# A change to a kernel

A Trainium2 kernel in raw Bass. Each change is traced through the code before it is run; then its result is given, and at the end why.

## The inputs

From the reference program:

~~~python
D_MODEL = 1024
BATCH = 1
SEQ = 512
DEPTH = 2
DEC_BATCH = 8
DEC_SEQ = 8
PAST_LEN = 1024
PAGE_SIZE = 128
HEAD_DIM = 64
SWA_WIDTH = D_MODEL // 2
N_Q_HEADS = SWA_WIDTH // HEAD_DIM
N_KV_HEADS = 2
Q_PER_KV = N_Q_HEADS // N_KV_HEADS
KV_WIDTH = N_KV_HEADS * HEAD_DIM
WINDOW = 128
ROPE_THETA = 500000.0
ROT_DIM = HEAD_DIM // 4
POOL_WINDOWS = (2, 4, 8, 16)
N_POOL_GROUPS = 4
POOL_WIDTH = D_MODEL // 4
POOL_GROUP = POOL_WIDTH // N_POOL_GROUPS
POOL_STATE = max(POOL_WINDOWS) - 1
N_MEM = 256
N_X_HEADS = 4
X_WIDTH = N_X_HEADS * HEAD_DIM
N_BRANCH = 3
IN_COLS = POOL_WIDTH + SWA_WIDTH + 2 * KV_WIDTH + X_WIDTH + N_BRANCH * D_MODEL
SPLITS = (POOL_WIDTH,
          POOL_WIDTH + SWA_WIDTH,
          POOL_WIDTH + SWA_WIDTH + KV_WIDTH,
          POOL_WIDTH + SWA_WIDTH + 2 * KV_WIDTH,
          POOL_WIDTH + SWA_WIDTH + 2 * KV_WIDTH + X_WIDTH)
D_FF = 256 * math.ceil(8 * D_MODEL / 3 / 256)
ALPHA = (2 * DEPTH) ** 0.25
BETA = (8 * DEPTH) ** -0.25
~~~

The reference program's inputs, by name, type and shape:

~~~text
x_prompt: float32 [1, 512, 1024]
x_sample: float32 [8, 8, 1024]
cache_swa_k: float32 [2, 8, 128, 2, 64]
cache_swa_v: float32 [2, 8, 128, 2, 64]
state_pool: float32 [2, 8, 15, 256]
cache_mem_k: float32 [2, 8, 256, 4, 64]
cache_mem_v: float32 [2, 8, 256, 4, 64]
mem_prompt: float32 [1, 256, 1024]
w_mem_k: float32 [2, 1024, 256]
w_mem_v: float32 [2, 1024, 256]
ffn1_w_gate: float32 [2, 1024, 2816]
ffn1_w_up: float32 [2, 1024, 2816]
ffn1_w_down: float32 [2, 2816, 1024]
ln1_g: float32 [2, 1024]
ln1_b: float32 [2, 1024]
w_in: float32 [2, 1024, 4352]
pool_mix: float32 [2, 4, 64, 64]
pool_scale: float32 [2, 256]
attn_sink: float32 [2, 8]
w_br_pool: float32 [2, 256, 1024]
w_br_swa: float32 [2, 512, 1024]
w_br_cross: float32 [2, 256, 1024]
w_o: float32 [2, 1024, 1024]
ln2_g: float32 [2, 1024]
ln2_b: float32 [2, 1024]
ffn2_w_gate: float32 [2, 1024, 2816]
ffn2_w_up: float32 [2, 1024, 2816]
ffn2_w_down: float32 [2, 2816, 1024]
ln3_g: float32 [2, 1024]
ln3_b: float32 [2, 1024]
~~~

## The kernel

This version passes the check below. Parts that the changes do not touch are left out, as marked.

~~~python
from contextlib import ExitStack
import concourse.bass as bass
from concourse import mybir
F32 = mybir.dt.float32
F32R = mybir.dt.float32r
ALU = mybir.AluOpType
ACT = mybir.ActivationFunctionType
AX = mybir.AxisListType
L = 2
P = 128
D = 1024
KC = D // P
T_PROMPT = 512
DEC_B, DEC_T = 8, 8
T = T_PROMPT + DEC_B * DEC_T
TH = T // 2
# ... lines 17 to 23 left out
N_GATE_EARLY = 12
ALPHA = (2 * 2) ** 0.25
LN_EPS = 1e-5
# ... lines 27 to 32 stand in the diff
Q_IN = 34
Q_GATES = 39
Q_MERGE = 45
Q_WO = 55
PAIRS = 93
# ... lines 38 to 64 left out
C_COS, C_SIN, C_ID, C_ROT, C_ONES = 0, T, 2 * T, 2 * T + P, 2 * T + 2 * P
# ... lines 66 to 75 left out
TMP = XP_P + DEC_B * XP_S
def build(nc, wblk, x0, mem0, cst_d, par_d, mks_d, mvs_d, kcs_d, vcs_d, sps_d,
          y_out, kT_out, v_out, poolp_out, pools_out, mk_out, mv_out, kc_out, vc_out):
    with ExitStack() as ctx:
        def sb(name, shape, dt=F32):
            return ctx.enter_context(nc.sbuf_tensor(name, [P] + shape, dt))
        def sem(name):
            return ctx.enter_context(nc.semaphore(name))
# ... lines 84 to 89 left out
        tmp = sb("tmp", [4, TMP])
# ... lines 91 to 93 left out
        eps = sb("eps", [1])
        prob1 = sb("prob1", [4 * 256])
# ... lines 96 to 116 left out
        parts = {}
        for name, n in (("q", 4 * T), ("k", T), ("v", 5 * P), ("xq", 2 * T), ("xpp", 2 * XP_P), ("xps", 2 * DEC_B * XP_S),
                        ("prob0", 4 * 256), ("pt", 2 * 512), ("qbd", DEC_B * 64), ("xbd", 2 * DEC_B * 32)):
            parts[name] = at(name, off, [n])
            off += (n * 4 + 31) // 32 * 32
        assert off <= MB + 2 * KC * T * 4
        q = parts["q"][:, :].rearrange("p (g t) -> p g t", g=4)
        k = parts["k"]
        v = parts["v"][:, :].rearrange("p (s c) -> p s c", s=5)
        xq = parts["xq"][:, :].rearrange("p (c t) -> p c t", c=2)
# ... lines 127 to 132 stand in the diff
        pair = [ctx.enter_context(nc.psum_tensor(f"pair{i}", [P, 2, 512], F32)) for i in range(2)]
        S = ctx.enter_context(nc.psum_tensor("S", [P, 2, 512], F32))
        TP = ctx.enter_context(nc.psum_tensor("TP", [P, 2, 512], F32))
        ident = cst[:, C_ID:C_ID + P]
        rot = cst[:, C_ROT:C_ROT + P]
        ones = cst[:, C_ONES:C_ONES + P]
        def halves(t):
            return t[:, :, 0:TH]
        def two(ap):
            return ap.rearrange("p (h t) -> p h t", h=2)
        cst_in, mem_in, x_in, par_in = sem("cst_in"), sem("mem_in"), sem("x_in"), sem("par_in")
        raw_in = [sem("raw_in0"), sem("raw_in1")]
        mem_out, memkv_in = sem("mem_out"), sem("memkv_in")
        caches_in, values_in, state_in = sem("caches_in"), sem("values_in"), sem("state_in")
        stored, final_out = sem("stored"), sem("final_out")
        w_hi, w_lo = sem("w_hi"), sem("w_lo")
        blk_done = sem("blk_done")
        pair_free = [sem("pair_free0"), sem("pair_free1")]
        s_free, t_free = sem("s_free"), sem("t_free")
        x_hi = sem("x_hi")
        x_lo, x_lo_p = sem("x_lo"), sem("x_lo_p")
        x_full = sem("x_full")
# ... lines 155 to 162 stand in the diff
        tr_done, pt_half, pv_done, y_hi = sem("tr_done"), sem("pt_half"), sem("pv_done"), sem("y_hi")
        diff_ready, mix_done = sem("diff_ready"), sem("mix_done")
        merge_sum, merge_hi, merge_ready = sem("merge_sum"), sem("merge_hi"), sem("merge_ready")
        small_set = sem("small_set")
        block = ctx.enter_context(nc.Block())
        def pq(l, off):
            return l * PAIRS + (PAIR_MEM + off)
        def n_use(l, off):
            return l * USES + (U_MEM + off)
        def s_count(l, name):
# ... lines 173 to 182 stand in the diff
                return x_lo_p, l * (6 * m) + (n * 2 * m + h * m + BY_POOL.index(c) + 1)
            m = len(BY_DVE)
            return x_lo, l * (6 * m) + (n * 2 * m + h * m + BY_DVE.index(c) + 1)
# ... lines 186 to 193 stand in the diff
            return MERGED.index(mm)
        def score_view(t, kind):
            if kind == "swa_sample":
                if t is S:
# ... lines 198 to 226 left out
        def _(sp):
# ... lines 228 to 249 left out
            with sp.Fori(0, L) as l:
# ... lines 251 to 255 left out
                sp.wait_ge(x_full, x_full_count(l, 0))
# ... lines 257 to 296 left out
            sp.wait_ge(x_full, x_full_count(L, 0))
# ... lines 298 to 301 left out
        def _(act):
            act.sem_inc(pair_free[0], 1)
            act.sem_inc(pair_free[1], 1)
            act.sem_inc(s_free, 1)
            act.sem_inc(t_free, 1)
            act.sem_inc(x_full, 1)
            def round_w(qq, s, first=False):
                act.wait_ge(raw_in[s], (qq + 1) * 16)
                if not first:
                    act.wait_ge(blk_done, qq * 2 + s - 1)
                nc.scalar.activation(wh[:, s, :], raw[:, s, :], ACT.Copy).then_inc(w_hi, 1)
# ... lines 313 to 318 left out
            for h in range(2):
                for c in range(KC):
                    nc.scalar.activation(xh[:, c, half(h)], x[:, c, half(h)], ACT.Copy).then_inc(x_hi, 1)
            with act.Fori(0, L) as l:
                for what in range(2):
                    for s in range(2):
                        b = l * 4 + (2 * what + s)
                        act.wait_ge(blk_done, b + 1)
                        dst = mtmp[:, bass.ds(l, 1), :].rearrange("p o n -> p (o n)")
                        src = pair[s][:, 0, 0:N_MEM]
# ... lines 329 to 331 left out
                            nc.scalar.activation(
                                dst[:, 2 * N_MEM:].rearrange("p (j f) -> p j f", j=2)[:, :, s * P:(s + 1) * P],
                                src.rearrange("p (j f) -> p j f", j=2), ACT.Copy).then_inc(pair_free[s], 1)
# ... lines 335 to 340 stand in the diff
                    qq = pq(l, Q_GU[f]) + j
                    u = n_use(l, U_GU[f]) + j
                    act.wait_ge(blk_done, qq * 2 + 1)
                    act.wait_ge(pair_free[1], u + 1)
                    nc.scalar.activation(two(tmp[:, 0, 0:T]), halves(pair[0]), ACT.Silu).then_inc(pair_free[0], 1)
                    round_w(qq + 1, 0)
# ... lines 347 to 370 stand in the diff
                        b = par[:, P_LN + 16 * n + 8 + c:P_LN + 16 * n + 8 + c + 1]
                        last = nc.scalar.activation(xh[:, c, half(h)], x[:, c, half(h)], ACT.Identity, bias=b)
                        if c in BY_POOL:
# ... lines 374 to 379 stand in the diff
                layer_norm(l, 0, pq(l, Q_IN))
                prime(ACT.Exp)
                def in_blk(off, s):
                    act.wait_ge(blk_done, pq(l, Q_IN + off) * 2 + s + 1)
# ... lines 384 to 392 left out
                nc.scalar.activation(v[0:64, 4, :], pair[1][0:64, 1, 0:P], ACT.Copy).then_inc(pair_free[1], 1)
                round_w(pq(l, Q_IN + 3), 1)
                for c in range(2):
                    in_blk(3, c)
                    nc.scalar.activation(two(xq[:, c, :]), halves(pair[c]), ACT.Copy, scale=HD ** -0.5).then_inc(pair_free[c], 1)
                    round_w(pq(l, Q_IN + 4), c)
                def softmax_exp(i):
# ... lines 400 to 405 left out
                    for j in range(2 * na):
                        last = nc.scalar.activation(dst[:, j // 2, j % 2, f:], src[:, j // 2, j % 2, f:], ACT.Exp,
                                                    bias=small[:, j:j + 1], accum_out=small[:, 8 + j:9 + j])
                    if kind in ("cross", "cross_sample"):
                        last.then_inc(s_free, 1)
                        act.drain().then_inc(exp_done, 1)
                    else:
                        nc.scalar.activation(small[:, 16:20], small[:, 4:8], ACT.Exp).then_inc(exp_done, 1)
                def copy_pt(i):
                    kind = GROUPS[i][0]
                    act.wait_ge(tr_done, l * NG + i + 1)
                    if kind == "swa_sample":
                        nc.scalar.activation(pt[:, 0:512], TP[:, 0, :], ACT.Copy)
                        nc.scalar.activation(pt[0:64, 512:1024], TP[0:64, 1, :], ACT.Copy).then_inc(t_free, 1)
                    elif kind == "cross_sample":
                        nc.scalar.activation(pt[:, 0:512], TP[:, 0, :], ACT.Copy).then_inc(t_free, 1)
                    elif first_key(GROUPS[i]):
                        nc.scalar.activation(pt[:, 512:1024], TP[:, 1, :], ACT.Copy).then_inc(t_free, 1)
                    else:
                        nc.scalar.activation(pt[:, :].rearrange("p (a n) -> p a n", a=2), TP[:, :, :], ACT.Copy).then_inc(t_free, 1)
# ... lines 426 to 430 left out
                def pool_hi(c):
                    act.wait_ge(mix_done, l * 2 + c + 1)
                    nc.scalar.activation(two(yh[:, c, :]), halves(S), ACT.Copy, scale=par[:, P_SCALE + c:P_SCALE + c + 1]).then_inc(y_hi, 1)
                softmax_exp(0)
                for i in range(NG):
# ... lines 436 to 448 left out
                    else:
                        gi = i - 2
                        act.wait_ge(blk_done, pq(l, Q_GATES) * 2 + gi + 1)
# ... lines 452 to 456 left out
                with act.Fori(0, 2) as i:
                    for n, (what, mm) in enumerate(MERGE_STEPS):
                        qq = pq(l, Q_MERGE + n // 2) + i * 5
                        act.wait_ge(blk_done, qq * 2 + n % 2 + 1)
                        if what < 3:
                            m_old = i * 2 + (mm - 4)
                            act.wait_ge(merge_sum, l * 8 + i * 4 + (mm - 4) + 1)
                            nc.scalar.activation(two(gates[:, bass.ds((m_old * 3 + what) * T, T)]), halves(pair[n % 2]),
                                                 ACT.Tanh, scale=0.5).then_inc(pair_free[n % 2], 1)
                            round_w(qq + 1, n % 2)
                        else:
                            round_w(qq + 1, n % 2)
                            act.wait_ge(merge_sum, l * 8 + i * 4 + merge_order(mm) + 1)
# ... lines 470 to 478 stand in the diff
        @block.vector
        def _(dve):
            def rest_w(qq, s):
                dve.wait_ge(w_hi, qq * 2 + s + 1)
                nc.vector.tensor_tensor(wl[:, s, :], raw[:, s, :], wh[:, s, :].bitcast(F32), ALU.subtract).then_inc(w_lo, 1)
            nc.vector.memset(eps[:, :], LN_EPS)
# ... lines 485 to 487 left out
            nc.vector.tensor_tensor(meml[:, :, :], mem[:, :, :], memh[:, :, :].bitcast(F32), ALU.subtract).then_inc(mem_ready, 1)
            for s in range(2):
                rest_w(0, s)
            for h in range(2):
                for c in BY_DVE:
                    dve.wait_ge(x_hi, x_hi_count(0, 0, h, c))
                    nc.vector.tensor_tensor(xl[:, c, half(h)], x[:, c, half(h)], xh[:, c, half(h)].bitcast(F32),
                                            ALU.subtract).then_inc(x_lo, 1)
# ... lines 496 to 508 stand in the diff
                    qq = pq(l, Q_GU[f]) + j
                    u = n_use(l, U_GU[f]) + j
                    rest_w(qq + 1, 0)
                    dve.drain()
                    dve.wait_ge(blk_done, qq * 2 + 2)
                    dve.wait_ge(pair_free[0], u + 2)
                    nc.vector.scalar_tensor_tensor(out=two(tmp[:, 1, 0:T]), in0=two(tmp[:, 0, 0:T]), scalar=0.5,
                                                   in1=halves(pair[1]), op0=ALU.mult, op1=ALU.mult).then_inc(pair_free[1], 1)
                    rest_w(qq + 1, 1)
# ... lines 518 to 582 stand in the diff
                nc.vector.memset(qbd, 0.0)
                nc.vector.memset(xbd, 0.0)
                def rope(i):
                    dst = q[:, i, :] if i < 4 else k[:, :]
                    dve.drain()
                    dve.wait_ge(rot_done, l * 5 + i + 1)
                    nc.vector.tensor_tensor(dst, tmp[:, i % 2, 0:T], cst[:, C_COS:C_COS + T], ALU.mult)
                    nc.vector.tensor_tensor(two(prob[0][:, 0:T]), two(cst[:, C_SIN:C_SIN + T]), halves(S), ALU.mult).then_inc(s_free, 1)
                    dve.drain()
                    nc.vector.tensor_tensor(dst, dst, prob[0][:, 0:T], ALU.add).then_inc(rope_done, 1)
# ... lines 593 to 613 left out
                def softmax_max(i):
# ... lines 615 to 618 left out
                    if kind == "swa":
# ... lines 620 to 622 left out
                        last.then_inc(s_free, 1)
                    elif kind == "swa_sample":
# ... lines 625 to 629 left out
                        last.then_inc(s_free, 1)
                    masked = kind in ("swa", "swa_sample")
                    if masked:
                        dve.drain()
# ... lines 634 to 637 left out
                    if masked:
                        dve.drain()
                        if kind == "swa":
                            kv = GROUPS[i][2]
                            nc.vector.tensor_tensor(small[:, 0:4], small[:, 0:4], small[:, 32 + 4 * kv:36 + 4 * kv], ALU.min)
                            dve.drain()
# ... lines 644 to 650 left out
                def softmax_div(i):
# ... lines 652 to 655 left out
                    if kind in ("swa", "swa_sample"):
                        nc.vector.tensor_tensor(small[:, 8:12], small[:, 8:12], small[:, 16:20], ALU.add)
                        dve.drain()
                    nc.vector.reciprocal(small[:, 20:20 + nj], small[:, 8:8 + nj])
                    dve.drain()
# ... lines 661 to 667 left out
                def out_lo(i):
# ... lines 669 to 671 left out
                    last.then_inc(t_free, 1)
                def pool_lo(c):
                    dve.wait_ge(y_hi, l * (NG + 2) + 4 + 2 * c + 1)
                    nc.vector.scalar_tensor_tensor(out=two(yl[:, c, :]), in0=halves(S), scalar=par[:, P_SCALE + c:P_SCALE + c + 1],
                                                   in1=two(yh[:, c, :]).bitcast(F32), op0=ALU.mult, op1=ALU.subtract).then_inc(s_free, 1)
# ... lines 677 to 687 left out
                with dve.Fori(0, 2) as i:
                    for n, (what, mm) in enumerate(MERGE_STEPS):
                        qq = pq(l, Q_MERGE + n // 2) + i * 5
                        rest_w(qq + 1, n % 2)
                        if what == 3:
# ... lines 693 to 696 left out
                            dve.wait_ge(blk_done, qq * 2 + n % 2 + 1)
# ... lines 698 to 702 left out
                            for (b, ps, freed), out in zip(((2, pair[n % 2], pair_free[n % 2]), (0, S, s_free), (1, TP, t_free)), part):
                                g = gates[:, bass.ds((gslot + b) * T, T)]
                                nc.vector.scalar_tensor_tensor(out=two(out), in0=two(g), scalar=1.0, in1=halves(ps),
                                                               op0=ALU.add, op1=ALU.mult).then_inc(freed, 1)
                            dve.drain()
                            nc.vector.tensor_tensor(acc, acc, part[1], ALU.add)
                            dve.drain()
                            nc.vector.tensor_tensor(acc, acc, part[2], ALU.add).then_inc(merge_sum, 1)
# ... lines 711 to 727 stand in the diff
                for h in range(2):
                    for c in BY_POOL:
                        pool.wait_ge(x_hi, x_hi_count(l, n + 1, h, c))
                        nc.gpsimd.tensor_tensor(xl[:, c, half(h)], x[:, c, half(h)], xh[:, c, half(h)].bitcast(F32),
                                                ALU.subtract).then_inc(x_lo_p, 1)
                for h in range(2):
                    for c in BY_DVE:
                        b = par[:, P_LN + 16 * n + 8 + c:P_LN + 16 * n + 8 + c + 1]
# ... lines 736 to 741 stand in the diff
                            tmp[:, t, XP_P:TMP].rearrange("p (b t) -> p b t", b=DEC_B))
                src = (xpp[:, c, :].unsqueeze(1), xps[:, c, :, :])
# ... lines 744 to 746 left out
                for step in range(2 if c == 0 else 4):
# ... lines 748 to 752 left out
                    pool.drain()
# ... lines 754 to 756 left out
            for h in range(2):
                for c in BY_POOL:
                    pool.wait_ge(x_hi, x_hi_count(0, 0, h, c))
                    nc.gpsimd.tensor_tensor(xl[:, c, half(h)], x[:, c, half(h)], xh[:, c, half(h)].bitcast(F32),
# ... lines 761 to 766 stand in the diff
                pool.wait_ge(state_in, l * 32 + 32)
                for c in range(2):
                    pool.wait_ge(pair_free[c], n_use(l, U_IN + 4) + 2)
                    bufs = windows(c, 2, 3)
                    dp = tmp[:, c, 0:T_PROMPT]
                    ds_ = tmp[:, c, T_PROMPT:T].rearrange("p (b t) -> p b t", b=DEC_B)
# ... lines 773 to 778 left out
                    pool.drain()
                    for h in range(2):
                        a = slice(h * 64, h * 64 + 64)
                        wp, _ = bufs[h]
                        nc.gpsimd.tensor_tensor(dp[a, 0:16], wp[a, 0, POOL_STATE:POOL_STATE + 16],
                                                cst[a, C_TAB + 16 * c:C_TAB + 16 * c + 16], ALU.mult)
                    pool.drain()
# ... lines 786 to 792 stand in the diff
            def mm3(out, wt, xt, kk, nk, halves=(0, 1)):
                for h in halves:
                    nc.tensor.matmul(out(h), wt[0], xt[0](h), start=(kk == 0), stop=False)
                for h in halves:
                    nc.tensor.matmul(out(h), wt[0], xt[1](h), start=False, stop=False)
                for h in halves:
                    last = nc.tensor.matmul(out(h), wt[1], xt[0](h), start=False, stop=(kk == nk - 1))
# ... lines 800 to 808 left out
            def project(l, qq, s, u, halfway=None):
# ... lines 810 to 814 left out
                last.then_inc(blk_done, 1)
            def project_first(l, n, qq, u):
                begin(qq, 0, u)
                begin(qq, 1, u)
                for h in range(2):
                    for c in range(KC):
                        pe.wait_ge(*x_split(l, n, h, c))
                        for s in range(2):
                            last = mm3(lambda h: pair[s][:, h, 0:TH], wt(s, c), (xs(xh, c), xs(xl, c)), c, KC, (h,))
                            if h == 1 and c == KC - 1:
                                last.then_inc(blk_done, 1)
            pe.wait_ge(mem_ready, 1)
            with pe.Fori(0, L) as l:
                for s in range(2):
# ... lines 829 to 832 left out
                    last.then_inc(blk_done, 1)
                for s in range(2):
                    begin(l * 2 + 1, s, l * 2 + 1)
                    for j in range(2):
                        js = slice(j * P, (j + 1) * P)
                        for c in range(KC):
                            w2 = wt(s, c)
# ... lines 840 to 857 stand in the diff
                        if h == 0:
                            begin(qq, s, u)
                        for c in range(tiles):
# ... lines 861 to 873 stand in the diff
                    for s in range(2):
# ... lines 875 to 881 stand in the diff
                        begin(qq, nb % 2)
                        pe.wait_ge(h_split, l * (2 * FC) + (f * FC + min(8 * n + 8, FC)))
                        if n == 0:
# ... lines 885 to 893 stand in the diff
                down(3, 1, range(1))
                finish_halves(l, 2 * f, pq(l, Q_DOWN[f] + 11),
                              [(1, 8, hidden, 8, FC, None), (1, 6, hidden, 16, FC, None)])
            pe.wait_ge(cst_in, 16)
            with pe.Fori(0, L) as l:
                ffn(l, 0)
                def rotate(i):
                    pe.wait_ge(pair_free[i % 2], n_use(l, U_IN + i // 2) + 2)
                    pe.wait_ge(s_free, s_count(l, ("rot", i)) + 1)
# ... lines 903 to 905 left out
                def scores(i):
                    g = GROUPS[i]
                    pe.wait_ge(s_free, s_count(l, ("scores", i)) + 1)
# ... lines 909 to 939 left out
                def transposes(i):
                    g = GROUPS[i]
                    pe.wait_ge(prob_ready, l * NG + i + 1)
                    pe.wait_ge(t_free, t_count(l, ("tr", i)) + 1)
# ... lines 944 to 1017 left out
                last.then_inc(blk_done, 1)
# ... lines 1019 to 1035 left out
                with pe.Fori(0, 2) as i:
                    for n, (what, mm) in enumerate(MERGE_STEPS):
# ... lines 1038 to 1046 left out
                        for dst, tiles in (pool, cross, swa) if n == 0 else (cross, pool, swa):
                            if n == 0 and dst is pair[s]:
                                pe.wait_ge(t_free, t_count(l, ("pv", NG - 1)) + 2)
                            if dst is S:
                                pe.wait_ge(s_free, l * NS + (S_USE[("merge", o)] + 1) + i * 4)
                            if dst is TP:
                                pe.wait_ge(t_free, l * NT + (T_USE[("merge", o)] + 1) + i * 4)
                            for j, c in enumerate(tiles):
                                last = mm3(lambda h: dst[:, h, 0:TH], wt(s, c), (xs(yh, c), xs(yl, c)), j, len(tiles))
                        last.then_inc(blk_done, 1)
# ... lines 1057 to 1060 left out
                for s, n in turns:
                    if n == 0:
                        begin(pq(l, Q_WO), s, n_use(l, U_WO))
                    if s == 0:
                        pe.wait_ge(merge_ready, l * 8 + n + 1)
# ... lines 1066 to 1075 stand in the diff
                              [(s, KC, merged, 0, KC, n_use(l, U_WO + 3)) for s in range(2)])
                ffn(l, 1)
def _tiles(w, cols, np):
    return w[:, cols].reshape(-1, P, P).transpose(1, 0, 2).reshape(P, -1)
def pack_weights(a, np):
    perm = np.array([(kv * 4 + g) * HD + d for g in range(4) for kv in range(2) for d in range(HD)])
    blocks = []
# ... lines 1083 to 1208 left out
~~~

## The check

Each version is built for the chip and then run in the instruction-level simulator with its race detector on. The run must end, and the outputs must be finite and agree with the reference within bounds. A version can fail by a data race, a semaphore race, a deadlock, NaN or inf, wrong values, a read of memory that it has not written, or a refusal by the build. The simulator fills memory that was never written with NaN and refuses most reads of bytes that still belong to an earlier tile.

## Change 1, to the kernel above

~~~diff
--- before.py
+++ after.py
@@ -27,6 +27,8 @@
 NEG = -1.0e30
 BY_POOL = (1, 3, 5, 6)
 BY_DVE = tuple(c for c in range(KC) if c not in BY_POOL)
+TAIL = ((7,), (6, 7), (7,))
+N_SUMMED = sum(KC - len(t) for t in TAIL)
 PAIR_MEM = 4
 Q_GU = {0: 0, 1: 59}
 Q_DOWN = {0: 22, 1: 81}
@@ -127,6 +129,7 @@
         xpp = parts["xpp"][:, :].rearrange("p (c t) -> p c t", c=2)
         xps = parts["xps"][:, :].rearrange("p (c b t) -> p c b t", c=2, b=DEC_B)
         pt = parts["pt"]
+        offset_sq = prob1
         prob = [parts["prob0"], prob1]
         qbd = parts["qbd"][:, :].rearrange("p (b r) -> p b r", b=DEC_B)
         xbd = parts["xbd"][:, :].rearrange("p (c b r) -> p c b r", c=2, b=DEC_B)
@@ -155,8 +158,13 @@
         mem_hi, mem_ready = sem("mem_hi"), sem("mem_ready")
         h_hi, h_split = sem("h_hi"), sem("h_split")
         half_done = sem("half_done")
-        sum_ready, mean_done, cent = sem("sum_ready"), sem("mean_done"), sem("cent")
-        sq_ready, sq_used, std_ready, normed = sem("sq_ready"), sem("sq_used"), sem("std_ready"), sem("normed")
+        first_ready, pivot_done = sem("first_ready"), sem("pivot_done")
+        shifted, sq_ready, summed = sem("shifted"), sem("sq_ready"), sem("summed")
+        tail_ready, tail_sq = sem("tail_ready"), sem("tail_sq")
+        mean_done, var_done = sem("mean_done"), sem("var_done")
+        offset_ready = sem("offset_ready")
+        var_ready, std_ready = sem("var_ready"), sem("std_ready")
+        normed = sem("normed")
         qraw_ready, rot_done, rope_done = sem("qraw_ready"), sem("rot_done"), sem("rope_done")
         qbd_ready, xbd_ready = sem("qbd_ready"), sem("xbd_ready")
         scores_done, max_ready, exp_done, prob_ready = sem("scores_done"), sem("max_ready"), sem("exp_done"), sem("prob_ready")
@@ -173,10 +181,15 @@
             return l * NS + S_USE[name]
         def t_count(l, name):
             return l * NT + T_USE[name]
+        VAR1_AT = 3
         def x_hi_count(l, n, h, c):
             return l * (3 * 2 * KC) + (n * 2 * KC + h * KC + c + 1)
         def norm_count(l, n, h, c):
             return l * (3 * 2 * KC) + (n * 2 * KC + h * KC + c + 1)
+        def chunk_count(l, n, m):
+            return l * N_SUMMED + (sum(KC - len(TAIL[j]) for j in range(n)) + 1) + m
+        def half_count(l, n, h):
+            return l * 6 + (2 * n + h + 1)
         def x_split(l, n, h, c):
             if c in BY_POOL:
                 m = len(BY_POOL)
@@ -186,8 +199,8 @@
         def x_full_count(l, n):
             m = 2 * len(BY_DVE)
             return l * (3 * m) + (n * m + 1)
-        def squares(h, c):
-            return tmp[:, c % 2, half(c // 2 % 2)]
+        def squares(m):
+            return tmp[:, (1, 3)[m % 2], 0:T]
         def half(h):
             return slice(h * TH, (h + 1) * TH)
         def merge_order(mm):
@@ -335,6 +348,12 @@
                         round_w(l * 2 + (what + 1), s)
             def prime(function):
                 nc.scalar.activation(small[:, 60:61], small[:, 61:62], function)
+            def square(l, n, m, odd, wait=True):
+                act.wait_ge(shifted, chunk_count(l, n, m))
+                if wait:
+                    act.wait_ge(summed, chunk_count(l, n, m) - 2)
+                xm = x[:, bass.ds(m, 1), :].rearrange("p o t -> p (o t)")
+                nc.scalar.activation(squares(odd), xm, ACT.Square).then_inc(sq_ready, 1)
             def ffn(l, f):
                 prime(ACT.Silu)
                 with act.Fori(0, FC) as j:
@@ -347,24 +366,40 @@
                     round_w(qq + 1, 1)
                     act.wait_ge(pair_free[1], u + 2)
                     nc.scalar.activation(Hh[:, bass.ds(j * T, T)], tmp[:, 1, 0:T], ACT.Copy).then_inc(h_hi, 1)
-                with act.Fori(0, 11) as i:
-                    for s in range(2):
-                        round_w(pq(l, Q_DOWN[f]) + i + 1, s)
+                def down(i, steps, peeled):
+                    for nb in steps:
+                        round_w(pq(l, Q_DOWN[f] + nb // 2) + i * 3 + 1, nb % 2)
+                        if nb == 1 and peeled != 0:
+                            square(l, 2 * f, i * 2 - 1, 1)
+                        if nb == 4:
+                            square(l, 2 * f, i * 2, 0, wait=peeled != 0)
+                down(0, range(6), 0)
+                with act.Fori(1, 3) as i:
+                    down(i, range(6), None)
+                down(3, range(4), 3)
+                square(l, 2 * f, 6, 0)
             def layer_norm(l, n, nxt):
                 prime(ACT.Sqrt)
-                for h in range(2):
-                    for c in range(KC):
-                        act.wait_ge(cent, norm_count(l, n, h, c))
-                        if h == 1 or c >= 4:
-                            act.wait_ge(sq_used, norm_count(l, n, h, c - 4))
-                        nc.scalar.activation(squares(h, c), x[:, c, half(h)], ACT.Square).then_inc(sq_ready, 1)
-                        if h == 0 and c == 3:
-                            round_w(nxt, 0)
+                def tail_squares(h):
                     if h == 0:
-                        round_w(nxt, 1)
-                    act.wait_ge(sq_used, norm_count(l, n, h, KC - 1))
-                    nc.scalar.activation(tmp[:, 3, half(h)], S[:, h, 0:TH], ACT.Sqrt,
-                                         bias=eps[:, 0:1]).then_inc((std_ready, s_free)[h], 1)
+                        act.wait_ge(summed, chunk_count(l, n, 5))
+                    act.wait_ge(tail_ready, half_count(l, n, h))
+                    for m in TAIL[n]:
+                        last = nc.scalar.activation(squares(m)[:, half(h)], x[:, m, half(h)], ACT.Square)
+                    last.then_inc(tail_sq, 1)
+                def offset_square(h):
+                    act.wait_ge(mean_done, half_count(l, n, h))
+                    nc.scalar.activation(offset_sq[:, half(h)], TP[:, h, 0:TH], ACT.Square).then_inc(offset_ready, 1)
+                def std(h):
+                    act.wait_ge(var_ready, half_count(l, n, h))
+                    nc.scalar.activation(tmp[:, 3, half(h)], tmp[:, 3, half(h)], ACT.Sqrt, bias=eps[:, 0:1]).then_inc(std_ready, 1)
+                tail_squares(0)
+                offset_square(0)
+                round_w(nxt, 0)
+                std(0)
+                round_w(nxt, 1)
+                tail_squares(1)
+                offset_square(1)
                 for h in range(2):
                     for c in range(KC):
                         act.wait_ge(normed, norm_count(l, n, h, c))
@@ -374,6 +409,8 @@
                             act.drain()
                             last = nc.scalar.activation(x[:, c, half(h)], x[:, c, half(h)], ACT.Identity, bias=b)
                         last.then_inc(x_hi, 1)
+                        if h == 0 and c == VAR1_AT:
+                            std(1)
             with act.Fori(0, L) as l:
                 ffn(l, 0)
                 act.wait_ge(par_in, l * 16 + 16)
@@ -470,9 +507,12 @@
                             m = i * 2 + mm
                             nc.scalar.activation(mgh[:, bass.ds(m * T, T)], tmp[:, merge_order(mm) % 2, 0:T],
                                                  ACT.Copy).then_inc(merge_hi, 1)
-                with act.Fori(0, 3) as i:
-                    for s in range(2):
-                        round_w(pq(l, Q_WO) + i + 1, s)
+                for b in range(6):
+                    round_w(pq(l, Q_WO + 1 + b // 2), b % 2)
+                    if b >= 2:
+                        square(l, 1, b - 2, b % 2, wait=b >= 4)
+                square(l, 1, 4, 0)
+                square(l, 1, 5, 1)
                 layer_norm(l, 1, pq(l, Q_GU[1]))
                 ffn(l, 1)
                 layer_norm(l, 2, pq(l, PAIRS))
@@ -496,13 +536,23 @@
             with dve.Fori(1, PAIR_MEM + 1) as i:
                 for s in range(2):
                     rest_w(i, s)
-            def add_residual(m, s, x_whole):
-                xm = x[:, bass.ds(m, 1), :].rearrange("p o t -> p (o t)")
-                dve.wait_ge(x_full, x_whole)
-                nc.vector.scalar_tensor_tensor(out=two(xm), in0=two(xm), scalar=ALPHA, in1=halves(pair[s]),
+            def chunk(m):
+                return x[:, bass.ds(m, 1), :].rearrange("p o t -> p (o t)")
+            def add_residual(l, n, m, s, first=False):
+                dve.wait_ge(x_full, x_full_count(l, n))
+                nc.vector.scalar_tensor_tensor(out=two(chunk(m)), in0=two(chunk(m)), scalar=ALPHA, in1=halves(pair[s]),
                                                op0=ALU.mult, op1=ALU.add).then_inc(pair_free[s], 1)
-                dve.drain()
-                nc.vector.tensor_tensor(tmp[:, 2, 0:T], tmp[:, 2, 0:T], xm, ALU.add)
+                d = dve.drain()
+                if first:
+                    d.then_inc(first_ready, 1)
+            def shift(l, n, m, first=False):
+                if first:
+                    dve.wait_ge(pivot_done, l * 3 + (n + 1))
+                nc.vector.scalar_tensor_tensor(out=two(chunk(m)), in0=halves(TP), scalar=-float(KC), in1=two(chunk(m)),
+                                               op0=ALU.mult, op1=ALU.add).then_inc(shifted, 1)
+            def zero_sums():
+                nc.vector.memset(tmp[:, 2, 0:T], 0.0)
+                nc.vector.memset(tmp[:, 0, 0:T], 0.0)
                 dve.drain()
             def ffn(l, f):
                 with dve.Fori(0, FC) as j:
@@ -518,65 +568,89 @@
                     dve.wait_ge(h_hi, l * (2 * FC) + (f * FC + 1) + j)
                     hj = bass.ds(j * T, T)
                     nc.vector.tensor_tensor(Hl[:, hj], tmp[:, 1, 0:T], Hh[:, hj].bitcast(F32), ALU.subtract).then_inc(h_split, 1)
-                nc.vector.memset(tmp[:, 2, 0:T], 0.0)
-                dve.drain()
-                def down(i, steps):
-                    for n in steps:
-                        qq = pq(l, Q_DOWN[f] + n // 2) + i * 3
-                        rest_w(qq + 1, n % 2)
-                        if n % 3 == 2:
-                            dve.wait_ge(blk_done, qq * 2 + n % 2 + 1)
-                            add_residual(i * 2 + n // 3, n // 3, x_full_count(l, 2 * f))
-                with dve.Fori(0, 3) as i:
+                zero_sums()
+                def down(i, steps, peeled=None):
+                    for nb in steps:
+                        qq = pq(l, Q_DOWN[f] + nb // 2) + i * 3
+                        rest_w(qq + 1, nb % 2)
+                        if nb == 3 and peeled == 0:
+                            shift(l, 2 * f, 0, first=True)
+                        if nb % 3 == 2:
+                            m = i * 2 + nb // 3
+                            dve.wait_ge(blk_done, qq * 2 + nb % 2 + 1)
+                            first = peeled == 0 and nb == 2
+                            add_residual(l, 2 * f, m, nb // 3, first)
+                            if not first:
+                                shift(l, 2 * f, m)
+                down(0, range(6), 0)
+                with dve.Fori(1, 3) as i:
                     down(i, range(6))
                 down(3, range(4))
             def layer_norm(l, n, nxt, tail):
-                def residual(h):
-                    for m, s in tail:
+                parts = list(zip(TAIL[n], tail))
+                def finish_sum(h):
+                    for m, s in parts:
                         xm = x[:, m, half(h)]
                         last = nc.vector.scalar_tensor_tensor(out=xm, in0=xm, scalar=ALPHA, in1=pair[s][:, h, 0:TH],
                                                               op0=ALU.mult, op1=ALU.add)
                         if h == 1:
                             last.then_inc(pair_free[s], 1)
-                        dve.drain()
-                        nc.vector.tensor_tensor(tmp[:, 2, half(h)], tmp[:, 2, half(h)], xm, ALU.add)
-                    dve.drain().then_inc(sum_ready, 1)
-                def center(h):
-                    dve.wait_ge(mean_done, l * 6 + (2 * n + h + 1))
-                    for c in range(KC):
-                        nc.vector.tensor_tensor(x[:, c, half(h)], x[:, c, half(h)], TP[:, h, 0:TH], ALU.subtract).then_inc(cent, 1)
+                    dve.drain()
+                    for m, s in parts:
+                        xm = x[:, m, half(h)]
+                        last = nc.vector.scalar_tensor_tensor(out=xm, in0=TP[:, h, 0:TH], scalar=-float(KC), in1=xm,
+                                                              op0=ALU.mult, op1=ALU.add)
+                    last.then_inc(tail_ready, 1)
+                def center(h, chunks):
+                    for c in chunks:
+                        last = nc.vector.tensor_tensor(x[:, c, half(h)], x[:, c, half(h)], TP[:, h, 0:TH], ALU.subtract)
+                    return last
+                def variance(h):
+                    dve.wait_ge(var_done, half_count(l, n, h))
+                    nc.vector.tensor_tensor(tmp[:, 3, half(h)], S[:, h, 0:TH], offset_sq[:, half(h)], ALU.subtract)
+                    d = dve.drain()
+                    d.then_inc(var_ready, 1)
+                    if h == 1:
+                        dve.drain().then_inc(s_free, 1)
                 def scale(h):
-                    nc.vector.reciprocal(tmp[:, 3, half(h)], tmp[:, 3, half(h)])
-                    dve.drain()
                     for c in range(KC + 1):
                         if c < KC:
                             g = par[:, P_LN + 16 * n + c:P_LN + 16 * n + c + 1]
                             xc = x[:, c, half(h)]
                             nc.vector.scalar_tensor_tensor(out=xc, in0=xc, scalar=g, in1=tmp[:, 3, half(h)],
                                                            op0=ALU.mult, op1=ALU.mult).then_inc(normed, 1)
+                        if h == 0 and c == VAR1_AT:
+                            variance(1)
                         if c - 1 in BY_DVE:
                             b = par[:, P_LN + 16 * n + 8 + c - 1:P_LN + 16 * n + 8 + c]
                             dve.wait_ge(x_hi, x_hi_count(l, n + 1, h, c - 1))
                             nc.vector.scalar_tensor_tensor(out=xl[:, c - 1, half(h)], in0=x[:, c - 1, half(h)], scalar=b,
                                                            in1=xh[:, c - 1, half(h)].bitcast(F32), op0=ALU.add,
                                                            op1=ALU.subtract).then_inc(x_lo, 1)
+                def reciprocal(h):
+                    dve.wait_ge(std_ready, half_count(l, n, h))
+                    nc.vector.reciprocal(tmp[:, 3, half(h)], tmp[:, 3, half(h)])
+                    dve.drain()
                 dve.wait_ge(half_done, l * 3 + (n + 1))
-                residual(0)
-                center(0)
+                finish_sum(0)
+                dve.wait_ge(offset_ready, half_count(l, n, 0))
+                center(0, range(3))
+                variance(0)
+                center(0, range(3, KC))
                 rest_w(nxt, 0)
+                reciprocal(0)
                 dve.wait_ge(blk_done, nxt * 2)
-                residual(1)
-                center(1)
-                dve.drain().then_inc(t_free, 1)
+                finish_sum(1)
                 rest_w(nxt, 1)
-                dve.wait_ge(std_ready, l * 3 + (n + 1))
                 scale(0)
-                dve.wait_ge(s_free, s_count(l, f"var{n}") + 2)
+                dve.wait_ge(offset_ready, half_count(l, n, 1))
+                center(1, range(KC)).then_inc(t_free, 1)
+                reciprocal(1)
                 scale(1)
             with dve.Fori(0, L) as l:
                 ffn(l, 0)
                 dve.wait_ge(par_in, l * 16 + 16)
-                layer_norm(l, 0, pq(l, Q_IN), [(7, 1)])
+                layer_norm(l, 0, pq(l, Q_IN), (1,))
                 nc.vector.tensor_scalar(par[:, P_SCALE:P_SCALE + 2], par[:, P_SCALE:P_SCALE + 2], 0.5, None, ALU.mult)
                 nc.vector.tensor_scalar(small[:, 32:41], par[:, P_SINK:P_SINK + 9], -1.0, None, ALU.mult)
                 nc.vector.memset(xpp[:, :, 0:POOL_STATE], 0.0)
@@ -711,17 +785,18 @@
                             dve.wait_ge(merge_hi, l * 8 + i * 4 + o + 1)
                             mt = bass.ds(m * T, T)
                             nc.vector.tensor_tensor(mgl[:, mt], acc, mgh[:, mt].bitcast(F32), ALU.subtract).then_inc(merge_ready, 1)
-                nc.vector.memset(tmp[:, 2, 0:T], 0.0)
-                dve.drain()
-                with dve.Fori(0, 3) as i:
-                    for s in range(2):
-                        qq = pq(l, Q_WO) + i
-                        rest_w(qq + 1, s)
-                        dve.wait_ge(blk_done, qq * 2 + s + 1)
-                        add_residual(i * 2 + s, s, x_full_count(l, 1))
-                layer_norm(l, 1, pq(l, Q_GU[1]), [(6, 0), (7, 1)])
+                zero_sums()
+                for m in range(6):
+                    rest_w(pq(l, Q_WO + 1 + m // 2), m % 2)
+                    dve.wait_ge(blk_done, pq(l, Q_WO + m // 2) * 2 + m % 2 + 1)
+                    add_residual(l, 1, m, m % 2, first=m == 0)
+                    if m == 1:
+                        shift(l, 1, 0, first=True)
+                    if m > 0:
+                        shift(l, 1, m)
+                layer_norm(l, 1, pq(l, Q_GU[1]), (0, 1))
                 ffn(l, 1)
-                layer_norm(l, 2, pq(l, PAIRS), [(7, 1)])
+                layer_norm(l, 2, pq(l, PAIRS), (1,))
         @block.gpsimd
         def _(pool):
             def finish_norm(l, n):
@@ -736,6 +811,13 @@
                         pool.wait_ge(*x_split(l, n + 1, h, c))
                         nc.gpsimd.tensor_tensor(x[:, c, half(h)], x[:, c, half(h)], b.to_broadcast([P, TH]),
                                                 ALU.add).then_inc(x_full, 1)
+            def sums(l, n):
+                for m in range(KC - len(TAIL[n])):
+                    pool.drain()
+                    pool.wait_ge(shifted, chunk_count(l, n, m))
+                    nc.gpsimd.tensor_tensor(tmp[:, 2, 0:T], tmp[:, 2, 0:T], x[:, m, :], ALU.add)
+                    pool.wait_ge(sq_ready, chunk_count(l, n, m))
+                    nc.gpsimd.tensor_tensor(tmp[:, 0, 0:T], tmp[:, 0, 0:T], squares(m), ALU.add).then_inc(summed, 1)
             def windows(c, t0, t1):
                 def view(t):
                     return (tmp[:, t, 0:XP_P].unsqueeze(1),
@@ -761,6 +843,7 @@
                                             ALU.subtract).then_inc(x_lo_p, 1)
             pool.wait_ge(cst_in, 16)
             with pool.Fori(0, L) as l:
+                sums(l, 0)
                 pool.wait_ge(par_in, l * 16 + 16)
                 finish_norm(l, 0)
                 pool.wait_ge(rope_done, l * 5 + 5)
@@ -786,7 +869,9 @@
                     nc.gpsimd.tensor_tensor(dp, dp, xpp[:, c, POOL_STATE:XP_P], ALU.subtract)
                     nc.gpsimd.tensor_tensor(ds_, ds_, xps[:, c, :, POOL_STATE:XP_S], ALU.subtract)
                     pool.drain().then_inc(diff_ready, 1)
+                sums(l, 1)
                 finish_norm(l, 1)
+                sums(l, 2)
                 finish_norm(l, 2)
         @block.tensor
         def _(pe):
@@ -840,18 +925,27 @@
                             last = mm3(lambda h: pair[s][:, 0, js], (memh[:, c, js], meml[:, c, js]),
                                        (lambda h: w2[0], lambda h: w2[1]), c, KC, (0,))
                     last.then_inc(blk_done, 1)
+            def pivot(l, n):
+                pe.wait_ge(first_ready, l * 3 + (n + 1))
+                pe.wait_ge(t_free, t_count(l, f"mean{n}") + 1)
+                for h in range(2):
+                    last = nc.tensor.matmul(TP[:, h, 0:TH], ones, x[:, 0, half(h)], start=True, stop=True)
+                last.then_inc(pivot_done, 1)
             def mean(l, n, h):
-                pe.wait_ge(sum_ready, l * 6 + (2 * n + h + 1))
-                if h == 0:
-                    pe.wait_ge(t_free, t_count(l, f"mean{n}") + 1)
-                nc.tensor.matmul(TP[:, h, 0:TH], ones, tmp[:, 2, half(h)], start=True, stop=True).then_inc(mean_done, 1)
-            def variance(l, n, h):
+                pe.wait_ge(summed, chunk_count(l, n, KC - len(TAIL[n]) - 1))
+                pe.wait_ge(tail_ready, half_count(l, n, h))
+                nc.tensor.matmul(TP[:, h, 0:TH], ones, tmp[:, 2, half(h)], start=True, stop=False)
+                for m in TAIL[n]:
+                    last = nc.tensor.matmul(TP[:, h, 0:TH], ones, x[:, m, half(h)], start=False, stop=(m == KC - 1))
+                last.then_inc(mean_done, 1)
+            def mean_square(l, n, h):
                 if h == 0:
                     pe.wait_ge(s_free, s_count(l, f"var{n}") + 1)
-                for c in range(KC):
-                    pe.wait_ge(sq_ready, norm_count(l, n, h, c))
-                    nc.tensor.matmul(S[:, h, 0:TH], ones, squares(h, c), start=(c == 0),
-                                     stop=(c == KC - 1)).then_inc(sq_used, 1)
+                pe.wait_ge(tail_sq, half_count(l, n, h))
+                nc.tensor.matmul(S[:, h, 0:TH], ones, tmp[:, 0, half(h)], start=True, stop=False)
+                for m in TAIL[n]:
+                    last = nc.tensor.matmul(S[:, h, 0:TH], ones, squares(m)[:, half(h)], start=False, stop=(m == KC - 1))
+                last.then_inc(var_done, 1)
             def finish_halves(l, n, qq, parts):
                 for h in range(2):
                     for s, (p, tiles, moving, k0, nk, u) in enumerate(parts):
@@ -861,13 +955,14 @@
                             last = mm3(lambda h: pair[p][:, h, 0:TH], wt(s, c), moving(k0 + c), k0 + c, nk, (h,))
                             if h == 1 and s == 0 and c == 4:
                                 mean(l, n, 0)
+                            if h == 1 and s == 0 and c == 6:
+                                mean_square(l, n, 0)
                         if h == 1:
                             last.then_inc(blk_done, 1)
                         elif s == 1:
                             last.then_inc(half_done, 1)
-                variance(l, n, 0)
                 mean(l, n, 1)
-                variance(l, n, 1)
+                mean_square(l, n, 1)
             def ffn(l, f):
                 project_first(l, 2 * f, pq(l, Q_GU[f]), n_use(l, U_GU[f]))
                 with pe.Fori(1, FC) as j:
@@ -875,7 +970,7 @@
                         project(l, pq(l, Q_GU[f]) + j, s, n_use(l, U_GU[f]) + j)
                 def hidden(kk):
                     return [lambda h, t=t: t[:, kk * T + h * TH:kk * T + (h + 1) * TH] for t in (Hh, Hl)]
-                def down(i, m, blocks):
+                def down(i, m, blocks, pivot_in=False):
                     for n in blocks:
                         nb = 3 * m + n
                         qq = pq(l, Q_DOWN[f] + nb // 2) + i * 3
@@ -885,9 +980,13 @@
                             pe.wait_ge(pair_free[m], n_use(l, U_DOWN[f]) + i + 1)
                         for c in range(8 if n < 2 else 6):
                             kk = 8 * n + c
+                            if pivot_in and kk == 4:
+                                pivot(l, 2 * f)
                             last = mm3(lambda h: pair[m][:, h, 0:TH], wt(nb % 2, c), hidden(kk), kk, FC)
                         last.then_inc(blk_done, 1)
-                with pe.Fori(0, 3) as i:
+                down(0, 0, range(3))
+                down(0, 1, range(3), pivot_in=True)
+                with pe.Fori(1, 3) as i:
                     for m in range(2):
                         down(i, m, range(3))
                 down(3, 0, range(3))
@@ -1066,10 +1165,12 @@
                     last = mm3(lambda h: pair[s][:, h, 0:TH], wt(s, MERGED[n]), merged(MERGED[n]), n, KC)
                     if n == KC - 1:
                         last.then_inc(blk_done, 1)
-                with pe.Fori(1, 3) as i:
+                for i in range(1, 3):
                     for s in range(2):
                         begin(pq(l, Q_WO) + i, s, n_use(l, U_WO) + i)
                         for c in range(KC):
+                            if (i, s, c) == (1, 0, KC // 2):
+                                pivot(l, 1)
                             last = mm3(lambda h: pair[s][:, h, 0:TH], wt(s, c), merged(c), c, KC)
                         last.then_inc(blk_done, 1)
                 finish_halves(l, 1, pq(l, Q_WO + 3),
~~~

### Trace

1. The diff, in order.
- Constants TAIL, N_SUMMED (7+6+7 = 20); `offset_sq` names `prob1`, [P,1024].
- Semaphores for the norm are replaced; `chunk_count`, `half_count` and `squares(m)` (tmp row 1 or 3) are new.
- ACT: whole-chunk `square`, peeled down loop, new `layer_norm`, WO loop unrolled.
- DVE: `add_residual`, `shift` (reads TP), `zero_sums` (tmp rows 2, 0), new `layer_norm`.
- Pool: `sums` into tmp rows 2 and 0.
- PE: `pivot` and `mean` in TP, `mean_square` in S, the last two placed in `finish_halves`; the first down pass is peeled and the WO loop unrolled.

2. Arithmetic. `center` subtracts TP in the old code too, so `ones` holds 1/1024. The pivot is sum(x0)/1024, and `scalar=-float(KC)` makes it the mean of chunk 0. Every chunk, chunk 0 and the tail included, gets the same shift. TP then holds the mean of the shifted values, S their mean square, and the variance is S - TP². `center` removes the remaining mean. The values are right, and the shift keeps cancellation small.

3. Counts. `chunk_count` bases are 0, 7, 13 with 20 per layer; Pool increments `summed` 7, 6, 7 times, ACT increments `sq_ready` and DVE `shifted` likewise. For FFN the ACT chunks are 0 (i=0, nb=4), 1, 2 (i=1), 3, 4 (i=2), 5 (i=3, nb=1), then 6. For WO they are 0..3 in the loop, then 4 and 5. Every half semaphore gets one increment per h, six a layer. `s_free` and `t_free` still get one each per norm: `drain().then_inc(s_free, 1)` at h=1, and the last centre instruction.

4. Round blocks. The old ACT loop rounded 22 blocks. The new one rounds 3·6 + 4 = 22, with pair offset `nb // 2 + i * 3 + 1`: 1..3, 4..6, 7..9, 10..11. Same order.

5. Does the FFN pivot deadlock? DVE at nb=2 adds residual 0 and increments `first_ready`. At nb=3 `rest_w` wants block 5, whose rounding waits for block 3. PE pivots in block 3 at kk=4, needing only `first_ready` and an already released TP. Block 3 weights came at DVE nb=1. Then `shift(..., first=True)` is satisfied. ACT `square` 0 comes after its nb=4 rounding, and DVE needed only block 5, already rounded at nb=3. Middle trip i=1: chunk 1 was shifted at DVE i=0, nb=5, using block 7, rounded before. Chunk 2 is shifted at nb=2, needing blocks up to 10. Last: chunk 6 needs block 22, and ACT has rounded through 23, which waited only for block 21. No cycle.

6. WO pivot. DVE m=0 supplies block 2 weights, frees pair[0] and raises `first_ready`. PE reaches block 2, c=4, and pivots. DVE m=1 needs block 3 rounding (after block 1), then waits `pivot_done`. ACT b=2 rounds block 4 after block 2, then squares 0. At b=5 it has rounded block 7, the last DVE needs for m=5. Closed.

7. Square buffers. Chunk m overwrites the row of m-2; the wait is `chunk_count(l, n, m) - 2`, exactly the count after chunk m-2. Chunk 1 at wait zero-relative is harmless. Chunk 0 without a wait writes row 1: its previous readers in FFN are ACT and DVE (Hh, Hl), and `shifted` follows them. In WO, DVE's last subtract of acc precedes `zero_sums` and its drain. Tail squares wait for chunk 5, which covers rows 1 and 3 as needed: 7 uses row 3, 6 uses row 1 only in n=1, after chunk 4.

8. Sum buffers. DVE memsets rows 2 and 0 and drains before the first `shifted`. Pool adds after it, with `pool.drain()` before each next round; all adds are partition-wise, so each Q7 core reads its own partitions. Each `summed` increment sits on the second add; a core runs its first add before its second, so the count covers both. PE `mean` waits for the last count, and `mean_square` follows in PE order.

9. TP and banks. h=0 and h=1 are separate 2 KiB banks. `mean(0)` overwrites the pivot in bank 0 only after `tail_ready` 0, which follows the DVE read of that bank; bank 1 keeps the pivot for `finish_sum(1)`. The Trainium skill (PSUM) says `first_mm` clears only the bank written, so bank 1 is kept. ACT's `offset_square(h)` waits `mean_done`; could DVE read the same bank then? `center(h)` waits `offset_ready` h, so ACT and DVE never meet there. S bank 0 is read by DVE after `var_done` 0, while PE writes bank 1 only.

10. Chunk hazards. Shift reads x after the drain in `add_residual`; chunk 0 also waits for PE's pivot. `center` overwrites x after Pool's and ACT's reads, through summed, mean and offset. Drains stand in `variance` and `reciprocal` before `scale` reads the centred chunks. In `finish_sum` the drain separates the two passes.

11. Is `offset_sq` half 1 written before `variance(1)`? That call sits inside `scale(0)` after c=3 and waits only `var_done` 1, which follows `tail_squares(1)` and not `offset_square(1)`; the explicit `offset_ready` wait comes later. But in `scale(0)` at c=1 DVE waits `x_hi` for chunk 0, since 0 is in BY_DVE. ACT issues that only after `offset_square(1)`, and the Trainium skill (PSUM page) gives ScalarE a strict FIFO queue. The wait at c=1 precedes c=3. Closed by `dve.wait_ge(x_hi, x_hi_count(l, n + 1, h, c - 1))`.

12. Norm cycle check. DVE `finish_sum(0)` follows `half_done`; PE mean(0) at c=4 and mean_square(0) at c=6 of the h=1, s=0 block get `tail_ready` and `tail_sq`. ACT then rounds nxt,0 after that block, does std(0), rounds nxt,1 after the last block, and does tail and offset for h=1. DVE `rest_w(nxt, 0)`, `reciprocal(0)`, `finish_sum(1)` and `rest_w(nxt, 1)` match that order. ACT std(1) follows x_hi of c=3, and DVE gives normed 3 before variance(1). DVE's later wait at c=5 for x_hi of chunk 4 needs std(1), which needs only `var_ready` 1, already given.

13. tmp row 3. Variance(h) writes its half after `var_done`, when PE has read the tail squares there. Row 3 half 1 is not touched by std(0), nor by scale(0) outside its call of variance(1).

14. Operands. Each DVE instruction has at most one PSUM tensor (TP, S or pair); Pool touches SBUF only; ACT reads PSUM and SBUF; matmuls read fp32 x and tmp from SBUF. `parts` in `layer_norm` is a local name. No SBUF is added.

15. Weighing. No fault remains. The riskiest access is DVE's read of `offset_sq` half 1 in `variance(1)`, closed by the x_hi wait of chunk 0. Left-out lines hold the merge part buffers and count tables, whose number of uses per norm is unchanged. The forecast is a pass.

Verdict before the run: it passes the check (chance of passing: 85 in 100).

### Result

The version passed the check.

## Why change 1 passed

A near version failed with a data race:

~~~text
RaceCondition: Single-core race (core 0)
WRITE(tmp) without proper synchronization with prior op READ(tmp) which is Pool instruction #25, but this WRITE is only synchronized with Pool instructions through #23.
Prior Instruction I-3859 :  PL TensorTensor wait:S[sq_ready]>=R[Pool_tmp_3854] out=[dt.float32@tmp_set:[[2844, 128], [1, 576]]] in=[dt.float32@tmp_set:[[2844, 128], [1, 576]], dt.float32@tmp_set+2133:[[2844, 128], [1, 576]]] op=AluOpType.add  update:S[summed]++1
[cut]
~~~

From that version to this one (the hunks that bear on the fault; 6 others are left out):

~~~diff
--- before.py
+++ after.py
@@ -380,4 +382,6 @@
                 prime(ACT.Sqrt)
                 def tail_squares(h):
+                    if h == 0:
+                        act.wait_ge(summed, chunk_count(l, n, 5))
                     act.wait_ge(tail_ready, half_count(l, n, h))
                     for m in TAIL[n]:
~~~

The easiest place to break is the tail square. For n = 0 and 2, `squares(7)` is tmp row 3, which Pool still reads for chunk 5. The last whole-chunk `square` is chunk 6, and its wait `chunk_count(l, n, m) - 2` proves only chunk 4 added. `tail_ready` comes from DVE, which has not waited on `summed`. So `act.wait_ge(summed, chunk_count(l, n, 5))` in `tail_squares(0)` is what orders the write.

The near version lacks that line. Its message names a Pool add reading offsets 0 and 2133 (3 x 711, row 3), with the writer synchronized through Pool #23 only, while the read is #25. With two adds per chunk, #23 and #25 fit the second adds of chunks 4 and 5. The message does not print the writer; it is likely the half-0 tail square of chunk 7.

For n = 1 the last whole square, chunk 5, proves only chunk 3, while the tail writes row 1 (read for chunk 4) and row 3 (chunk 5). The one wait covers both.

The rule, from the code and the message: a rewrite of a two-row ring must be ordered after that row's last read, here by the reader's count for that last use.

`offset_sq` is `prob1`, not `tmp`, so it is no part of this pair. Its half 1 is ordered by the `x_hi` wait of chunk 0.

On a chip. No chip run of this version is shown, and a pass in the simulator leaves that open.

The trace in hindsight. The forecast was right. Step 7 decided it: "Tail squares wait for chunk 5, which covers rows 1 and 3 as needed" names the wait that the printed hunk adds, though step 15 ranked `offset_sq` half 1 as riskier. Step 11's closing of that access also holds. Step 2's value of `ones` and step 15's count tables rest on left-out lines. The pass settles both for the simulator, together with the deadlock doubts of steps 5, 6 and 12.

To carry over. When a new tail reuses a two-row scratch ring, compute which reader count the writer's last wait proved and compare it with the last use of the row it overwrites; a ready signal from a third engine that never waited on that reader's last use, directly or through another engine, does not prove that use over.
